# A change to a kernel

A Trainium2 kernel in raw Bass. Each change is traced through the code before it is run; then its result is given, and at the end why.

## The inputs

From the reference program:

~~~python
D_MODEL = 1024
BATCH = 1
SEQ = 512
DEPTH = 2
HEAD_DIM = 64
N_GROUP_HEADS = 4
GROUP_WIDTH = N_GROUP_HEADS * HEAD_DIM
MIX_WIDTH = 4 * GROUP_WIDTH
MLA_Q_RANK = 256
MLA_KV_RANK = 128
MLA_NOPE = 64
MLA_ROPE = 32
MLA_V = 64
SWA_KV_HEADS = 2
SWA_WINDOW = 128
IDX_HEADS = 8
IDX_DIM = 32
DSA_TOPK = 256
FOX_HEADS = 4
D_FF = 4 * D_MODEL
ROPE_THETA = 10000.0
Q_BLOCK = 128
EPS = 1e-6
IN_SPLITS = (
    MLA_Q_RANK, MLA_KV_RANK, MLA_ROPE,
    GROUP_WIDTH, SWA_KV_HEADS * HEAD_DIM, SWA_KV_HEADS * HEAD_DIM,
    GROUP_WIDTH, GROUP_WIDTH, GROUP_WIDTH, IDX_HEADS * IDX_DIM, IDX_DIM, IDX_HEADS,
    GROUP_WIDTH, GROUP_WIDTH, GROUP_WIDTH, FOX_HEADS,
)
IN_WIDTH = sum(IN_SPLITS)
DEPTH_2 = 1
DN_HEADS = 8
DN_DK = 128
DN_DV = 128
DN_QK_WIDTH = DN_HEADS * DN_DK
DN_WIDTH = DN_HEADS * DN_DV
CONV_K = 4
CHUNK = 64
DIL_CONFIGS = ((128, 1), (512, 4), (2048, 16))
HEADS_PER_GROUP = 4
ATTN_HEADS = HEADS_PER_GROUP * len(DIL_CONFIGS)
ATTN_HEAD_DIM = 64
def setup_inputs(seed=0):
    out = dict(first_inputs(seed))
    for name, value in second_inputs(seed + 1).items():
        if name != "x":
            out[name + "_2"] = value
    return out
def setup_inputs(seed=0):
    import zlib
    import numpy as np
    out = dict(_drawn_inputs(seed))
    spreads = {}
    factors = {'mla_q_norm': 8.0,
     'mla_kv_norm': 5.834,
     'swa_sinks': 8.0,
     'fox_b_f': 2.816,
     'norm_w_2': 6.739,
     'ada_b_2': 7.878,
     'a_log_2': 2.984,
     'dn_norm_w_2': 8.0,
     'final_norm_w_2': 2.79}
    for name, (base, spread) in spreads.items():
        noise = np.random.default_rng([zlib.crc32(name.encode()), seed]).standard_normal(out[name].shape)
        drawn = base * np.exp(spread * noise) if base else spread * noise
        out[name] = __import__('jax').numpy.asarray(drawn.astype(out[name].dtype))
    for name, factor in factors.items():
        out[name] = (out[name] * factor).astype(out[name].dtype)
    return out
~~~

## The kernel

This version passes the check below. Parts that the changes do not touch are left out, as marked.

~~~python
import itertools
from contextlib import ExitStack, contextmanager
import numpy as np
import concourse.bass as bass
from concourse import mybir
F32 = mybir.dt.float32
F32R = mybir.dt.float32r
BF16 = mybir.dt.bfloat16
ACT = mybir.ActivationFunctionType
ALU = mybir.AluOpType
AX_X = mybir.AxisListType.X
P = 128
S = 512
D = 1024
# ... lines 15 to 53 left out
class WeightRing:
    def __init__(self, nc, ctx):
# ... lines 56 to 59 left out
        self.split = ctx.enter_context(nc.semaphore("weights_split"))
# ... lines 61 to 109 left out
    def sems(self):
        return self.landed + [self.rounded, self.split, self.items_done]
# ... lines 112 to 116 left out
def stage(nc, names):
    with ExitStack() as ctx:
        sems = [ctx.enter_context(nc.semaphore(n)) for n in names.split()]
        yield sems
        clear(nc, sems)
class Part:
    def __init__(self, nc, ctx):
        self.nc, self.ctx, self.block, self.made = nc, ctx, None, []
    def sems(self, prefix, names):
        made = [self.ctx.enter_context(self.nc.semaphore(f"{prefix}_{n}")) for n in names.split()]
        self.made += made
        return made
# ... lines 129 to 144 left out
def spread(ap, axis, n):
    ap = ap.unsqueeze(axis)
    shape = list(ap.shape)
    shape[axis] = n
    return ap.broadcast_to(shape)
Q_NORM, KV_NORM, PER_LAYER = 0, 2, 4
def opening(part, nc, sb, psum, weights, x, operand, small, a):
    ident = sb("ident", [P, P])
# ... lines 153 to 162 left out
    conv_cols = sb("conv_cols", [P, CONV * 3 * H])
# ... lines 164 to 167 left out
    with ExitStack() as ctx:
        early = ctx.enter_context(nc.sbuf_tensor("early_root", [P, 1], F32))
        window = ctx.enter_context(nc.sbuf_tensor("window", [P, 2 * P], F32))
# ... lines 171 to 174 left out
        sems, block = part.sems("opening", TAIL_SEMS + " filled cleared masked formed gains_landed vectors_landed others_landed "
                                "vectors_turned stored halved sinks_turned x_landed_0 x_landed_1 x_landed_2 x_landed_3"), part.block
        filled, cleared, masked, formed, gains_landed, vectors_landed, others_landed, vectors_turned, stored, halved = sems[-15:-5]
# ... lines 178 to 296 left out
TAIL_SEMS = ("gain_landed tile_done summed gated squared totalled rooted renormed squared_again rooted_again scaled turned "
             "high_rows low_rows tail_own")
class Norm:
    def __init__(self, psum, x, weights, ident, eps, small, work, operand, sems, again=None, ident_half=None):
        self.ident_half = ident_half
        self.SLOTS, self.TURNS = work.shape[1] - 1, 2
        self.psum, self.x, self.weights, self.ident, self.eps = psum, x, weights, ident, eps
        self.rows, self.gain, self.operand = work[:, 0:self.SLOTS, :], work[:, self.SLOTS, :], operand
# ... lines 305 to 366 left out
    def bank(self, t, b):
# ... lines 368 to 403 left out
        psum, weights = self.psum, self.weights
# ... lines 405 to 411 left out
        psum, weights = self.psum, self.weights
# ... lines 413 to 442 left out
    def add(self, dve, c, t, end, gate=None):
# ... lines 444 to 465 left out
        weights, end = self.weights, start + 2 * per_half
# ... lines 467 to 488 left out
        weights, end = self.weights, start + 2 * per_half
# ... lines 490 to 511 left out
def attention(block, psum, jobs, stores, ident, ident_half, probs, probs_t, stats, sems, besides=None, ready={},
              freed=None, turns_ready=(), values_ready=(), held=None, fill=None):
    (scored, found, shifted, powered, inverted, normed, turned, copied_act, copied_dve, valued, stored, stored_low,
     dve_own, besides_done, sink_shifted, sink_powered) = sems
# ... lines 516 to 524 left out
    def _(pe):
        def scores(p):
            pair = (2 * p, 2 * p + 1)
# ... lines 528 to 554 left out
        def values(p):
# ... lines 556 to 558 left out
            pair = (2 * p, 2 * p + 1)
# ... lines 560 to 594 left out
        own = Chain(dve, dve_own)
# ... lines 596 to 714 left out
ATTENTION_SEMS = ("scored found shifted powered inverted normed turned copied_act copied_dve valued stored stored_low "
                  "dve_own besides_done sink_shifted sink_powered")
def product_by_tokens(pe, psum, bank, weights, lhs, n_items, chunks, written=None, k=0):
# ... lines 718 to 729 left out
def product_by_channels(pe, psum, banks, weights, pair, chunks, written=None, ready=(), between=None):
# ... lines 731 to 736 left out
        for h, bank in enumerate(banks):
# ... lines 738 to 756 left out
class OutputProducts:
# ... lines 758 to 760 left out
        self.per_half, self.weights, self.lhs, self.psum, self.x = per_half, weights, lhs, psum, x
        self.block, self.ident, self.gain, self.scaled_rows, self.junk = part.block, ident, gain, scaled, junk
        self.operand = operand
# ... lines 764 to 792 left out
    def bank(self, c, t):
# ... lines 794 to 805 left out
        weights, k = self.weights, 0
# ... lines 807 to 837 left out
        out, high = (self.operand[:, 4 * c:4 * c + 4, j, t * P:(t + 1) * P] for j in (1, 0))
# ... lines 839 to 861 left out
        start, per_half, weights = self.start, self.per_half, self.weights
# ... lines 863 to 928 left out
def layers(nc, psum, x, operand, weights, consts, vectors, plans, small, besides_last, a, first, opened, begin):
    ident, ones, causal, (ident_half, causal_half, window), gate_forms, eps = consts
    all_gains, all_sinks, all_forget_bias = vectors
    table_rows = nc.inline_tensor(tables(), name="position_tables")
    for l, (_, n_out, n_down) in enumerate(plans):
        lay = ExitStack()
        def sb(name, shape, ctx=lay, dtype=F32):
            return ctx.enter_context(nc.sbuf_tensor(f"{name}_{l}", shape, dtype))
# ... lines 937 to 940 left out
        with opened if l == 0 else ExitStack() as whole:
            layer = first if l == 0 else whole.enter_context(part(nc))
            with ExitStack() as mix:
# ... lines 944 to 963 left out
                with ExitStack() as ctx:
                    jobs = layer_jobs(turned, values, gates, kept, causal_half, window, sinks)
                    n_jobs = len(jobs)
                    stores = [(pair[:, 0, :], lambda bank: bank, pair[:, 1, :]) for pair in lhs]
                    sems = layer.sems(f"mix_{l}", ATTENTION_SEMS)
                    scored, powered, stored_low = sems[0], sems[3], sems[11]
# ... lines 970 to 975 left out
                              sb("stats", [P, 5, n_jobs], ctx), sems,
# ... lines 977 to 1031 left out
    def __init__(self, psum, weights, turned_x, hidden, n, work, start, sems, summed=None):
        self.summed = summed
        self.psum, self.weights, self.turned_x, self.hidden, self.n, self.start = psum, weights, turned_x, hidden, n, start
        flat = work[:].rearrange("p r d -> p (r d)").rearrange("p (b s) -> p b s", s=S)
        self.relu, self.square = flat[:, 0:self.B], flat[:, self.B:2 * self.B]
        self.rectified, self.squared, self.rounded, self.low = sems
# ... lines 1038 to 1049 left out
        weights, B = self.weights, self.B
# ... lines 1051 to 1079 left out
def mlp(part, prefix, output, psum, x, weights, operand, hidden, n, work, per_half, ident, ident_half, eps, small, gain_row,
# ... lines 1081 to 1089 left out
    sems, block, input_ready = part.sems(prefix, names), part.block, (output.low_rows, 2 * T)
    rectified_1, squared_1, high_1, low_1, summed_1, masked = sems[n_tail:n_tail + 6]
    rectified, squares_done, high, low, biases_landed, rows_ready, columns_ready, bias_own = sems[-8:]
# ... lines 1093 to 1237 left out
def front(part, prefix, psum, weights, operand, turned, values, lat, gates, chosen, gains, forget_bias, gate_forms, small, ident, ident_half, causal,
# ... lines 1239 to 1268 left out
    sems, block, held = part.sems(prefix, names), part.block, {}
# ... lines 1270 to 1499 left out
        own = Chain(dve, dve_own)
# ... lines 1501 to 1597 left out
    def _(pool):
        own = Chain(pool, pool_own)
# ... lines 1600 to 1614 left out
        pool.wait_ge(squared, 2 * T)
        pool.tensor_copy(spread_f.rearrange("p t (h c) -> p t h c", h=4),
                         spread(lat[:, :, LATENT_W - 4:LATENT_W], 3, 32)).then_inc(repeated, 1)
# ... lines 1618 to 1644 left out
def layer_jobs(turned, values, gates, chosen, causal, window, sinks):
    jobs = []
    for group in JOB_ORDER:
        for pair in range(2):
# ... lines 1649 to 1687 left out
H = 8
CONV = 4
# ... lines 1690 to 1692 left out
GROUPS = 3
DILATION = (1, 4, 16)
def second_masks(decay_mask, level_masks, window_incl_half, residues_half, window_incl, residues):
    def build(pool, own):
# ... lines 1697 to 1711 left out
        keep(window_incl[:], [[-1, 2 * P]], P, 1, MASKED)
        keep(residues[:], [[-1, P]], 0, 1, MASKED)
        keep(residues[:].rearrange("p (j w) -> p j w", w=32), [[32, 4], [0, 32]], 31, -1, MASKED)
# ... lines 1715 to 1721 stand in the diff
    exps, lasts, restart, split = scratch
    sums, inverse_square, root = (scratch_cols for scratch_cols in tok_cols[1])
    cols = tok_cols[0]
# ... lines 1725 to 1729 left out
    tiles = [k_t[:, h, :] for h in range(H)] + [q_t[:, h, :] for h in range(H)] + [v_t[:, h, :] for h in range(H)]
    filters = list(range(H, 2 * H)) + list(range(H)) + list(range(2 * H, 3 * H))
    def tokens(dst, h):
        return dst[:, :, h * P:(h + 1) * P]
# ... lines 1734 to 1743 stand in the diff
            sp.dma_start(x_kept[:], x[:]).then_inc(x_stored, 16)
            weights.send(sp, end)
            sp.wait_ge(x_stored, 16)
        @block.tensor
        def _(pe):
            w = weights.take(pe)
            for k in range(KD):
                mm = product(pe, psum[0:2 * H, ROWS, :], [w[j][:, k, :] for j in (0, 1)],
                             [turned_x[:, k, j, :] for j in (0, 1)], start=(k == 0), stop=(k == KD - 1))
            weights.used(mm)
            def turn(c):
# ... lines 1755 to 1762 left out
                if c // H == 1:
                    pe.wait_ge(squared, c + 1)
# ... lines 1765 to 1771 left out
            def turn_rows():
                pe.wait_ge(decays_ready, 3)
                pe.wait_ge(beta_ready, 1)
# ... lines 1775 to 1785 left out
                mm.then_inc(rows_turned, 1)
# ... lines 1787 to 1795 left out
            for j in range(N - LAG, N):
                turn(j)
                keep_busy(pe, psum[:, 0, :], ident_half, 24)
                if j == N - LAG + 1:
                    pe.wait_ge(beta_scaled, 1)
                    pe.transpose(psum[0:T * H, ROWS, 0:P], cols[:, 0].rearrange("p t h -> p (t h)"), ident[:]
                                 ).then_inc(beta_turned, 1)
        @block.scalar
        def _(act):
            def evict(c):
# ... lines 1806 to 1808 left out
                act.activation(tokens(k_tok if c < H else v_tok, c % H), by_token(psum[:, TB[c % len(TB)], :]),
                               ACT.Copy).then_inc(evicted, 1)
            def gates(c):
# ... lines 1812 to 1815 left out
                if c == 1:
                    act.wait_ge(rows_read, 2)
                    act.activation(soft[:, 1, :], soft[:, 1, :], ACT.Ln).then_inc(rows_log, 1)
# ... lines 1819 to 1824 stand in the diff
                    act.wait_ge(inverse_ready, 1)
                    act.activation(root, inverse_square[:, 0], ACT.Sqrt).then_inc(root_ready, 1)
                    act.activation(cols[:, 6].rearrange("p t h -> p (t h)"), inverse_square[:, 1], ACT.Sqrt,
# ... lines 1828 to 1833 stand in the diff
                    gates(c)
                    if c % 2 == 0:
                        act.wait_ge(weights.items_done, start + c + 2)
                    if c >= 3:
                        act.wait_ge(activated, c - 2)
                    act.activation(before[:, c % 3, 3:3 + S], psum[:, c % NB, :], ACT.Copy).then_inc(copied, 1)
# ... lines 1840 to 1847 left out
        def _(dve):
            own = Chain(dve, row_own)
            col_own = Chain(dve, cols_own)
            def part(ap, a):
                return ap.rearrange("p (n a c) -> p n a c", a=2, c=half)[:, :, a, :]
            def gates(c):
# ... lines 1854 to 1865 left out
                if c == 2:
                    dve.wait_ge(rows_log, 1)
# ... lines 1868 to 1879 left out
                    dve.tensor_tensor(lasts[:, 2 * T:3 * T], first, second, ALU.add).then_inc(lasts_ready, 1)
                    dve.tensor_tensor(exps[:, 1, :].rearrange("p (n c) -> p n c", c=CH), spread(second, 2, CH),
                                      split.rearrange("p (n c) -> p n c", c=CH), ALU.subtract).then_inc(lasts_ready, 1)
                if c == LAG + 2:
                    dve.wait_ge(rows_turned, 1)
# ... lines 1885 to 1889 left out
                if c == 2 * H + REDUCE:
                    dve.wait_ge(reduced, 2 * H)
                    col_own(dve.tensor_scalar(sums, sums, EPS, None, ALU.add))
                    dve.reciprocal(inverse_square, sums).then_inc(inverse_ready, 1)
                if c == 2 * H + REDUCE + 2:
                    dve.wait_ge(root_ready, 2)
# ... lines 1896 to 1898 left out
                    dve.tensor_tensor(cols[:, 2], cols[:, 2], cols[:, 0], ALU.mult).then_inc(beta_scaled, 1)
            def reduce(c):
# ... lines 1901 to 1905 left out
                else:
                    dve.wait_ge(squared, c + 1)
                    src = squares[c % NSQ]
                dve.tensor_reduce(out, by_token(src), AX_X, ALU.add).then_inc(reduced, 1)
            dve.memset(before[:, :, 0:3], 0.0).then_inc(zeroed, 1)
            weights.low(dve, start - 1)
            own_taps = Chain(dve, zeroed)
            own_taps.n = 1
            for c in range(N):
# ... lines 1915 to 1919 left out
                own_taps(dve.tensor_scalar(acc, b[:, 0:S], conv_cols[:, f:f + 1], None, ALU.mult))
                for j in (1, 2):
                    own_taps(dve.scalar_tensor_tensor(out=acc, in0=b[:, j:j + S], scalar=conv_cols[:, 24 * j + f:24 * j + f + 1],
                                                      in1=acc, op0=ALU.mult, op1=ALU.add))
                dve.scalar_tensor_tensor(out=b[:, 3:3 + S], in0=b[:, 3:3 + S], scalar=conv_cols[:, 72 + f:73 + f], in1=acc,
                                         op0=ALU.mult, op1=ALU.add).then_inc(convolved, 1)
                if REDUCE <= c < REDUCE + 2 * H:
                    reduce(c - REDUCE)
            dve.wait_ge(beta_turned, 1)
# ... lines 1929 to 1936 stand in the diff
                else:
                    pool.wait_ge(activated, c + 1)
                    src = by_token(tiles[c])
# ... lines 1940 to 1943 left out
                pool.tensor_tensor(by_token(squares[c % NSQ]), src, src, ALU.mult).then_inc(squared, 1)
# ... lines 1945 to 1958 left out
def delta_order():
# ... lines 1960 to 1963 left out
    order += "base base dense base dense".split() * 10 + "dense dense base turn back".split() + ["dense"] * 10
    unit = "level scan dense level dense scan level dense dense level dense level dense reload".split()
    late = "level scan dense level dense scan level dense level dense level dense reload".split()
# ... lines 1967 to 1973 stand in the diff
    decs, vb, inverse_t = (y, lms[1]), eg, blocks
    G, HG = 2, 4
    N = T * G
    NH = H
# ... lines 1978 to 1984 left out
    def column(hh):
        return slice(hh * P, (hh + 1) * P)
# ... lines 1987 to 1990 left out
    def attn(i):
        t, g = i // G, i % G
        return k_t[:, HG * g:HG * (g + 1), t * P:(t + 1) * P]
# ... lines 1994 to 1997 left out
    with stage(nc, "beta_out beta_in formed argued decayed exp_ready lower_ready attn_ready q_decayed blocks_out "
# ... lines 1999 to 2008 left out
        def _(sp):
            def out():
                for t in range(T):
                    if t == 0:
                        for c in range(T):
                            sp.dma_start(beta_rows[NB * c:NB * (c + 1)].rearrange("b h i -> h b i"),
                                         beta_t[c * NH:(c + 1) * NH].rearrange("h (b i) -> h b i", b=NB)).then_inc(beta_out, 16)
                    sp.wait_ge(lower_ready, G * (t + 1))
                    for b in range(NB):
                        sp.dma_start(block_rows[NB * t + b].rearrange("h j i -> j h i"),
                                     diagonal(lt[:, t * NH * P:(t + 1) * NH * P], b)).then_inc(blocks_out, 16)
# ... lines 2020 to 2053 left out
            def spill(c):
                sp.wait_ge(evicted, c + 1)
                sp.dma_start(spilled[c], staging[:, c % SLOTS, :]).then_inc(spilled_slot[c % SLOTS], 16)
# ... lines 2057 to 2071 left out
        def _(pe):
            def form():
                for i in range(N):
                    t, g = i // G, i % G
                    tile = slice(t * P, (t + 1) * P)
                    bank = 3 * (i % 2)
                    if i >= 2:
                        pe.wait_ge(attn_ready, i - 1)
# ... lines 2080 to 2086 stand in the diff
                        pe.matmul(psum[:, bank + 1, column(hh)], k_t[:, h, tile], k_t[:, h, tile], start=True, stop=True)
                        mm = pe.matmul(psum[:, bank + 2, column(hh)], k_t[:, h, tile], q_t[:, h, tile], start=True, stop=True)
                    mm.then_inc(formed, 1)
                    yield
            def level():
                for i in range(N):
                    t, g = i // G, i % G
                    at = NH * P // G * g
                    for lv in range(2):
                        j = 2 * i + lv
                        pe.wait_ge(level_ready, j + 1)
                        if lv == 0:
# ... lines 2099 to 2102 left out
                            else:
                                pe.wait_ge(stored, i)
# ... lines 2105 to 2131 left out
            def scan():
                def read(i):
                    t, g = i // G, i % G
                    tile = slice(t * P, (t + 1) * P)
                    pe.wait_ge(stored, i + 1)
# ... lines 2137 to 2146 left out
                def products_of(i):
# ... lines 2148 to 2150 left out
                    else:
                        pe.wait_ge(stored, i + 1)
# ... lines 2153 to 2194 left out
        def _(act):
            def form():
                for i in range(N):
                    t, g = i // G, i % G
                    bank, dec = 3 * (i % 2), decs[i % 2]
# ... lines 2200 to 2210 left out
            def turn():
                act.wait_ge(inverted, 1)
                act.activation(matrix(inverse_t), matrix(inverse).rearrange("p r c -> p c r"), ACT.Copy).then_inc(inverse_turned, 1)
# ... lines 2214 to 2261 left out
        def _(dve):
# ... lines 2263 to 2265 left out
            def form():
                for i in range(N):
                    t, g = i // G, i % G
                    bank, dec = 3 * (i % 2), decs[i % 2]
# ... lines 2270 to 2319 left out
            def scan():
                for i in range(N):
                    t, g = i // G, i % G
                    c = slice(HG * P * g, HG * P * (g + 1))
                    if t:
                        dve.wait_ge(read_state, i - 1)
                        dve.tensor_tensor(v_tok[:, t, c], v_tok[:, t, c], psum[:, READ, :], ALU.subtract).then_inc(u_ready, 1)
# ... lines 2327 to 2348 left out
        def _(pool):
            def decay_queries(i):
# ... lines 2351 to 2354 left out
                pool.tensor_tensor(q_t[:, hs, tile], q_t[:, hs, tile], heads(eg), ALU.mult).then_inc(q_decayed, 1)
            def operands(i):
# ... lines 2357 to 2374 left out
                pool.tensor_tensor(heads(slot(i)), kk, spread(tok_cols[:, 2, t, hs], 2, P), ALU.mult).then_inc(k_ready, 1)
                pool.wait_ge(k_ready, i + 1)
                pool.tensor_tensor(kk, kk, spread(tok_cols[:, 3, t, hs], 2, P), ALU.mult).then_inc(k_decayed, 1)
# ... lines 2378 to 2381 left out
def row_gate_products(part, psum, weights, pair, pair_ready, merged, gate_ready, bank_free):
    start = weights.taken
    end = start + KD
    times_done, = part.sems("rows", "times_done")
# ... lines 2386 to 2415 left out
def second_items(w_in, w_proj_a, w_proj_b, w_out):
    one = lambda w: w.rearrange("o r c -> (o r) c")
    win, wa, wb, wout = (one(w) for w in (w_in, w_proj_a, w_proj_b, w_out))
    KB = wb.shape[0] // P
# ... lines 2420 to 2426 left out
    return items + out_items, n_conv, len(out_items), KB
def second_part(nc, psum, x, turned_x, weights, consts, vectors, masks, plan, small, out, a):
    ident, ones, causal, (ident_half, causal_half, window), gate_forms, eps = consts
    cols, conv_cols, head_vecs, gate_row, silu_c = vectors
    decay_mask, level_masks, window_incl_half, residues_half = masks
    _, n_conv, n_out, KB = plan
    n_conv += weights.taken
    with ExitStack() as all2:
        def sb(name, shape, ctx=all2, dtype=F32):
            return ctx.enter_context(nc.sbuf_tensor(name, shape, dtype))
        qk = sb("qk", [P, 2 * H, S])
        v_tok = sb("v_tok", [P, T, D])
        x_kept = nc.dram_tensor("x_kept", [P, T, D], F32, kind="Internal")
        spilled = nc.dram_tensor("spilled", [2 * H + KB, P, S], F32, kind="Internal")
        q_t, k_t = qk[:, 0:H, :], qk[:, H:2 * H, :]
        scratch = v_tok[:].rearrange("p t d -> p (t d)").rearrange("p (k s) -> p k s", k=H)
        with ExitStack() as conv:
            decay_rows = sb("decay_rows", [H, S], conv)
# ... lines 2445 to 2456 stand in the diff
                                      x[:, 3, :].rearrange("p (i s) -> p i s", i=2)) for i in range(2)],
                                     sb("soft", [H, 2, S], c2), sb("sigmoids", [2 * H, S], c2)[:],
                                     (x[0:H, 0, :].rearrange("p (a s) -> p a s", a=2), x[0:H, 2, 0:4 * T], x[0:H, 1, 0:S],
                                      x[0:H, 1, S:2 * S])), n_conv, (x, x_kept))
                flat_x, flat_v = (b[:].rearrange("p a c -> p (a c)") for b in (x, v_t))
                work = (flat_x, sb("inverse_rows", [P, D], ctx)[:],
                        sb("inverse_cols", [P, D], ctx)[:], flat_v[:, 2560:3072], flat_v[:, 3072:3584],
                        (flat_v[:, 3584:4096], sb("lower_64", [P, 512], ctx)[:]),
# ... lines 2465 to 2471 stand in the diff
                          ("inverse_out", [BLOCKS, H, SIZE, SIZE]), ("inverse_t_out", [BLOCKS, H, SIZE, SIZE]))), 2 * H + KB)
        merged = scratch
        with ExitStack() as ctx:
            y_pair = sb("y_pair", [P, KD, 2, S], ctx, F32R)
            q = sb("q_dilated", [P, KB, S], ctx)
            stats = sb("stats_2", [P, 5, 2 * GROUPS * 2 * T], ctx)
            y = x[:].rearrange("p t d -> p (t d)").rearrange("p (c s) -> p c s", s=S)[:, 0:KB, :]
            k = k_t[:, 0:KB, :]
            v = q_t.rearrange("p c s -> p (c s)")[:, 0:T * KB * P].rearrange("p (t c) -> p t c", t=T)
            with part(nc) as merge:
                stored, v_stored, low, gate_ready = projected_and_gated(
                    merge, psum, weights, turned_x, v_tok, q_t, y_pair, merged, k_t.rearrange("p c s -> p (c s)"), spilled, cols,
# ... lines 2484 to 2496 stand in the diff
                    n_out // 2, a["final_norm_w_2"].rearrange("(o d) -> o d", o=1), gate_row, qk[:, 0:2, :], out)
PROJECT_ORDER = ("dense dense gated dense gated dense gated dense gated dense gated dense gated dense gated dense gated dense gated "
                 "dense gated dense dense dense dense dense gated dense dense dense").split()
def projected_and_gated(part, psum, weights, operand, o_tok, z, y_pair, gate_a, junk, spilled, cols, ident, o_stats, v_t, q, k, v, C):
    base = weights.taken
    pairs = 3 * C // 2
    N_STATS = T * H
    order = PROJECT_ORDER
    found = [(dst[:, c, :], c // 2) for dst in (v_t, q, k) for c in range(C)]
    def by_head(ap):
        return ap.rearrange("p (h c) -> p h c", h=H)
    (z_landed, gate_landed, stored, o_squared, o_mean, o_root, o_own, o_scaled, z_ready, turned, gated, high, low, v_turned,
     v_stored, gate_ready) = part.sems("heads", "z_landed gate_landed stored o_squared o_mean o_root o_own o_scaled z_ready "
# ... lines 2510 to 2512 left out
    def _(sp):
        sp.dma_start(z, spilled[0:H].rearrange("c p s -> p c s")).then_inc(z_landed, 16)
        def dense():
            for d in range(2 * pairs):
                weights.send(sp, base + d + 1)
                if d == 12:
                    sp.wait_ge(turned, H)
                    sp.dma_start(gate_a, spilled[H:2 * H].rearrange("c p s -> p c s")).then_inc(gate_landed, 16)
# ... lines 2521 to 2523 left out
    def _(pe):
        def dense():
            for p in range(pairs):
                if p >= 2:
                    pe.wait_ge(stored, 2 * (p - 1))
# ... lines 2529 to 2537 left out
        def gated_steps():
# ... lines 2539 to 2552 left out
            pe.wait_ge(stored, C)
# ... lines 2554 to 2565 left out
    def _(act):
        def dense():
            for p in range(pairs):
                for i in range(2):
                    weights.high(act, base + 2 * p + i)
                    if i:
# ... lines 2572 to 2574 left out
                        for h in range(2):
                            dst, g = found[2 * p + h]
                            act.activation(in_order(dst, g), permuted(psum[:, 2 * (p % 2) + h, :], g),
                                           ACT.Copy).then_inc(stored, 1)
                    yield
        def gated_steps():
# ... lines 2581 to 2590 left out
            act.wait_ge(z_landed, 16)
            for h in range(H):
                act.activation(z[:, h, :], z[:, h, :], ACT.Silu).then_inc(z_ready, 1)
            yield
            for half in range(2):
                yield
                for h in range(4 * half, 4 * half + 4):
                    act.wait_ge(gated, h + 1)
                    act.activation(y_pair[:, h, 0, :], z[:, h, :], ACT.Copy).then_inc(high, 1)
                yield
            act.wait_ge(low, H)
            for c in range(C):
# ... lines 2603 to 2605 left out
                act.activation(v[:, :, c * P:(c + 1) * P], psum[:, 4 + c % 4, :].rearrange("p (t c) -> p t c", t=T),
                               ACT.Copy).then_inc(v_stored, 1)
# ... lines 2608 to 2614 left out
    def _(dve):
        own = Chain(dve, o_own)
# ... lines 2617 to 2620 left out
        def gated_steps():
# ... lines 2622 to 2628 left out
            for t in range(T):
                o = by_head(o_tok[:, t, :])
                dve.tensor_tensor(o, o, spread(o_stats[:, 3, t * H:(t + 1) * H], 2, P), ALU.mult).then_inc(o_scaled, 1)
            yield
            for half in range(2):
                for h in range(4 * half, 4 * half + 4):
                    dve.wait_ge(turned, h + 1)
                    dve.wait_ge(z_ready, h + 1)
# ... lines 2637 to 2639 left out
                for h in range(4 * half, 4 * half + 4):
                    dve.wait_ge(high, h + 1)
                    dve.tensor_tensor(y_pair[:, h, 1, :], z[:, h, :], y_pair[:, h, 0, :].bitcast(F32),
                                      ALU.subtract).then_inc(low, 1)
                yield
        woven(order, dense=dense(), gated=gated_steps())
    return stored, v_stored, low, gate_ready
def dilated_attention(part, ready, freed, psum, q, k, v, y, stats, C, window_incl, causal, residues, ident, ident_half, sb):
    jobs = []
    for g in range(GROUPS):
        for pair in range(2):
            for b, i in itertools.product(range(T), (2 * pair, 2 * pair + 1)):
                c = 2 * g + i // 2
                r = 64 * (i % 2)
                blocks = [b] if g else list(range(max(b - 1, 0), b + 1))
                w = len(blocks) * P
                keys = slice(blocks[0] * P, (b + 1) * P)
                mask = (window_incl[:, 2 * P - w:2 * P], causal[:], residues[:])[g]
                jobs.append(Job([(q[r:r + 64, c, b * P:(b + 1) * P], k[r:r + 64, c, keys])], w, mask, 64 ** -0.5,
                                [v[:, kb, c * P + r:c * P + r + 64] for kb in blocks]))
    stores = [(permuted(y[:, c, :], c // 2), lambda bank, g=c // 2: in_order(bank, g), None)
              for c in range(C)]
    sems = part.sems("dilated", ATTENTION_SEMS)
# ... lines 2663 to 2676 stand in the diff
    def _(sp):
        sp.wait_ge(*scores_done)
        sp.dma_start(z, spilled_z.rearrange("c p s -> p c s")).then_inc(z_landed, 16)
        weights.send(sp, base + KD)
        sp.wait_ge(z_landed, 16)
    @block.tensor
    def _(pe):
        def dense():
            for p in range(KD // 2):
                if p == 0:
                    pe.wait_ge(*powers_done)
                if p >= 2:
                    pe.wait_ge(stored, 2 * (p - 1))
# ... lines 2690 to 2698 left out
        def merge():
            yield
            pe.wait_ge(dve_own, 1)
            for g in range(GROUPS):
                for b in range(T):
                    src = stats[:, 3, 16 * g + b:16 * g + b + 13:4]
# ... lines 2705 to 2710 left out
                        out = out[:, 4 * b:4 * b + 4, :]
                    mm = pe.transpose(out, src, ident[:])
            mm.then_inc(turned, 1)
# ... lines 2714 to 2726 stand in the diff
    @block.scalar
    def _(act):
        def dense():
            for p in range(KD // 2):
                for i in range(2):
                    weights.high(act, base + 2 * p + i)
                    if i:
                        act.wait_ge(weights.items_done, base + 2 * p + 2)
                        for h in range(2):
                            act.activation(gate_b[:, 2 * p + h, :], psum[:, 2 * (p % 2) + h, :],
                                           ACT.Sigmoid).then_inc(stored, 1)
                    yield
        def merge():
            act.activation(stats[:, 2, :], stats[:, 1, :], ACT.Ln).then_inc(logged, 1)
            act.wait_ge(z_landed, 16)
            for c in range(C):
# ... lines 2743 to 2752 stand in the diff
                act.wait_ge(weighed, c + 1)
                act.activation(y_pair[:, c, 0, :], y[:, c, :], ACT.Copy).then_inc(high, 1)
            yield
        woven(order, dense=dense(), merge=merge())
    @block.vector
    def _(dve):
        own = Chain(dve, dve_own)
# ... lines 2760 to 2763 left out
        def merge():
            dve.wait_ge(logged, 1)
            by_head = [stats[:, i, :].rearrange("p (a b c) -> p a b c", b=T, c=2) for i in (2, 0)]
# ... lines 2767 to 2774 stand in the diff
                own(dve.tensor_copy(lse[:, g, :], psum[0:4, 4 + g, :]))
            own(dve.tensor_tensor(top[:, 0, :], lse[:, 0, :], lse[:, 1, :], ALU.max))
            own(dve.tensor_tensor(top[:, 0, :], top[:, 0, :], lse[:, 2, :], ALU.max))
            for g in range(GROUPS):
                own(dve.tensor_tensor(lse[:, g, :], lse[:, g, :], top[:, 0, :], ALU.subtract))
            yield
            yield
            dve.wait_ge(powered, 1)
            own(dve.tensor_tensor(top[:, 0, :], lse[:, 0, :], lse[:, 1, :], ALU.add))
            own(dve.tensor_tensor(top[:, 0, :], top[:, 0, :], lse[:, 2, :], ALU.add))
            own(dve.reciprocal(top[:, 1, :], top[:, 0, :]))
            for g in range(GROUPS):
# ... lines 2787 to 2792 stand in the diff
                                  ALU.subtract).then_inc(low, 1)
            for c in range(C):
                if c == 3:
                    yield
                dve.wait_ge(spread_done, c + 1)
                dve.wait_ge(weighted, c + 1)
                dve.tensor_tensor(y[:, c, :], y[:, c, :], psum[:, 4 + c % 4, :], ALU.mult).then_inc(weighed, 1)
                if c:
                    rest(c - 1)
            rest(C - 1)
            yield
# ... lines 2804 to 2809 stand in the diff
    return stored, weighed, low, weighted
def merged_and_last_products(part, gate_stored, banks_weighed, y_low, z_weighted, psum, weights, y_pair, C, gate_b, merged, operand, x, x_kept, ident, eps, small, work, per_half,
                             gain_row, gate_row, products, out):
    start = weights.taken
    last = start + KD
    sems = part.sems("last", TAIL_SEMS + " x_landed gate_taken merged_done high low out_landed")
    block = part.block
    x_landed, gate_taken, merged_done, high, low, out_landed = sems[-6:]
    tail = Residual(psum, x, weights, ident, eps, small, work, None, sems[:-6])
    @block.sync
    def _(sp):
        weights.send(sp, start + 1)
        sp.wait_ge(y_low, C)
        sp.dma_start(x[:], x_kept[:]).then_inc(x_landed, 16)
        weights.send(sp, last)
        sp.wait_ge(z_weighted, C)
# ... lines 2826 to 2832 left out
    def _(pe):
        for c in range(0, KD, 2):
            if c < 4:
                pe.wait_ge(gate_stored, 6 + c)
            else:
                pe.wait_ge(banks_weighed, C)
# ... lines 2839 to 2841 left out
    def _(act):
        def round_merged(c):
            act.wait_ge(merged_done, c + 1)
            act.activation(operand[:, c, 0, :], merged[:, c, :], ACT.Copy).then_inc(high, 1)
# ... lines 2846 to 2853 left out
    def _(dve):
        def rest(c):
            dve.wait_ge(high, c + 1)
            dve.tensor_tensor(operand[:, c, 1, :], merged[:, c, :], operand[:, c, 0, :].bitcast(F32),
                              ALU.subtract).then_inc(low, 1)
        for c in range(KD):
            weights.low(dve, start + c)
            dve.wait_ge(weights.items_done, start + 2 * (c // 2) + 2)
            dve.tensor_tensor(gate_b[:, c, :], psum[:, c, :], gate_b[:, c, :], ALU.mult).then_inc(gate_taken, 1)
            dve.wait_ge(gate_taken, c + 1)
            dve.tensor_tensor(merged[:, c, :], merged[:, c, :], gate_b[:, c, :], ALU.add).then_inc(merged_done, 1)
# ... lines 2865 to 2870 left out
def program(nc, a, out):
    with ExitStack() as ctx:
        def sb(name, shape, dtype=F32, ctx=ctx):
            return ctx.enter_context(nc.sbuf_tensor(name, shape, dtype))
        psum = ctx.enter_context(nc.psum_tensor("psum", [P, 8, 512], F32))
        x = sb("x_stream", [P, T, D])
        weights = WeightRing(nc, ctx)
# ... lines 2878 to 2880 left out
        weights.restart([i for plan in plans for i in plan[0]] + plan_2[0])
        operand = sb("operand", [P, KD, 2, S], F32R)
# ... lines 2883 to 2918 left out
~~~

## The check

Each version is built for the chip and then run in the instruction-level simulator with its race detector on. The run must end, and the outputs must be finite and agree with the reference within bounds. A version can fail by a data race, a semaphore race, a deadlock, NaN or inf, wrong values, a read of memory that it has not written, or a refusal by the build. The simulator fills memory that was never written with NaN and refuses most reads of bytes that still belong to an earlier tile. The race detector takes semaphore waits and drains, with what follows from them, as order. Queue order serves between TensorE's matmuls and transposes, except in the row-tile case below; on another engine it does not order a compute instruction's write after an earlier compute instruction's read, whatever the distance. It also counts as data races, when nothing orders them, two engines on one PSUM bank and 32-partition quadrant, reads included; two matmuls from different row tiles of one tiling mode into one bank and quadrant; and two Pool instructions in which different Q7 cores both read or both write the same 16 partitions, the cores being counted from each operand's start partition. A wait on an engine's compute instruction covers its earlier compute instructions. Most reads of SBUF or PSUM bytes last written under another tensor's name are refused, padding included.

## Change 1, to the kernel above

~~~diff
--- before.py
+++ after.py
@@ -1715,7 +1715,7 @@
         own(pool.tensor_copy(window_incl_half[:], window_incl[:]))
         own(pool.tensor_copy(residues_half[:], residues[:]))
     return build
-def convolved_heads(nc, psum, weights, turned_x, q_t, k_t, v_t, k_tok, v_tok, decay, beta_t, tok_cols, last_decay, conv_cols,
+def convolved_heads(nc, psum, weights, turned_x, q_t, k_t, v_t, k_tok, v_tok, decay, decay_pair, pick_head, beta_t, tok_cols, last_decay, conv_cols,
                     head_vecs, ident, ident_half, work, end, keep):
     before, sums_of_taps, squares, soft, sigmoids, scratch = work
     x, x_kept = keep
@@ -1734,10 +1734,10 @@
     def by_token(bank):
         return bank.rearrange("p (t c) -> p t c", t=T)
     with stage(nc, "x_stored zeroed copied convolved activated turned evicted squared reduced row_own rows_read rows_exp rows_log "
-                   "beta_ready lasts_ready decays_ready rows_turned cols_own inverse_ready root_ready beta_scaled beta_turned "
+                   "beta_ready lasts_ready decays_ready decay_high decay_low rows_turned cols_own inverse_ready root_ready beta_scaled beta_turned "
                    "beta_copied") as (
             x_stored, zeroed, copied, convolved, activated, turned, evicted, squared, reduced, row_own, rows_read, rows_exp,
-            rows_log, beta_ready, lasts_ready, decays_ready, rows_turned, cols_own, inverse_ready, root_ready, beta_scaled,
+            rows_log, beta_ready, lasts_ready, decays_ready, decay_high, decay_low, rows_turned, cols_own, inverse_ready, root_ready, beta_scaled,
             beta_turned, beta_copied), nc.Block() as block:
         @block.sync
         def _(sp):
@@ -1819,6 +1819,7 @@
                     act.activation(sigmoids, psum[0:2 * H, ROWS, :], ACT.Sigmoid).then_inc(beta_ready, 1)
                 if c == 3:
                     act.wait_ge(lasts_ready, 2)
+                    act.activation(decay_pair[0:H], decay, ACT.Copy).then_inc(decay_high, 1)
                     for ap in (exps[:, 0, :], exps[:, 1, :], lasts[:, 2 * T:3 * T]):
                         act.activation(ap, ap, ACT.Exp).then_inc(decays_ready, 1)
                 if c == 2 * H + REDUCE + 1:
@@ -1828,6 +1829,7 @@
                                    scale=1.0 / P).then_inc(root_ready, 1)
             weights.high(act, start - 1)
             act.wait_ge(zeroed, 1)
+            act.wait_ge(decay_low, 1)
             for c in range(N + 1):
                 if c < N:
                     weights.high(act, start + c + 1)
@@ -1929,8 +1931,16 @@
             dve.tensor_copy(beta_t, psum[0:T * H, ROWS, 0:P]).then_inc(beta_copied, 1)
         @block.gpsimd
         def _(pool):
+            pool.memset(decay_pair.bitcast(F32), 0.0).then_inc(decay_low, 1)
+            pool.tensor_tensor(pick_head, ident[0:32 + H, 0:H], ident[0:32 + H, 32:32 + H], ALU.add).then_inc(decay_low, 1)
             pool.wait_ge(x_stored, 16)
             for c in range(2 * H):
+                if c == 2:
+                    pool.wait_ge(decay_high, 1)
+                    pool.wait_ge(squared, c)
+                    pool.tensor_tensor(decay_pair[32:32 + H], decay, decay_pair[0:H].bitcast(F32),
+                                       ALU.subtract).then_inc(decay_low, 1)
+                    pool.wait_ge(decay_low, 3)
                 if c < H:
                     pool.wait_ge(evicted, c + 1)
                     src = tokens(k_tok, c)
@@ -1967,7 +1977,7 @@
     for i in range(G_UNITS):
         order += [step for step in (unit if i < G_UNITS - 5 else late) if step != "scan" or i]
     return order + ["scan", "scan"]
-def delta(nc, psum, weights, turned_x, spilled, staging, q_t, k_t, k_tok, v_tok, decay_rows, beta_t, tok_cols, last_decay,
+def delta(nc, psum, weights, turned_x, spilled, staging, q_t, k_t, k_tok, v_tok, decay_pair, pick_head, beta_t, tok_cols, last_decay,
           decay_mask, level_masks, ident, work, scratch, n_dense):
     lt, x_m, x_t, y, eg, lms, state, blocks, inverse, outer, beta = work
     beta_rows, block_rows, inverse_out, inverse_t_out = scratch
@@ -2080,7 +2090,7 @@
                         pe.wait_ge(exp_ready, i - 1)
                     for hh in range(HG):
                         h = HG * g + hh
-                        pe.matmul(psum[:, bank, column(hh)], ident[0:NH, h:h + 1].broadcast_to([NH, P]), decay_rows[:, tile],
+                        pe.matmul(psum[:, bank, column(hh)], pick_head[:, h:h + 1].broadcast_to([32 + NH, P]), decay_pair[:, tile],
                                   start=True, stop=True)
                     for hh in range(HG):
                         h = HG * g + hh
@@ -2445,12 +2455,14 @@
             beta_t = sb("beta_turned_rows", [T * H, P], conv)
             tok_cols = sb("tok_cols", [P, 7, T, H], conv)
             last_decay = sb("last_decay", [P, H, 2 * T], conv)
+            rounded_decay = sb("rounded_decay", [32 + H, S + H], conv, F32R)
+            decay_pair, pick_head = rounded_decay[:, 0:S], rounded_decay[:, S:S + H]
             with ExitStack() as ctx:
                 v_t = sb("v_t", [P, H, S], ctx)
                 k_tok = sb("k_tok", [P, T, D], ctx)
                 with ExitStack() as c2:
                     sums = sb("head_sums", [P, 5, T * H], c2)
-                    convolved_heads(nc, psum, weights, turned_x, q_t, k_t, v_t, k_tok, v_tok, decay_rows[:], beta_t[:],
+                    convolved_heads(nc, psum, weights, turned_x, q_t, k_t, v_t, k_tok, v_tok, decay_rows[:], decay_pair, pick_head, beta_t[:],
                                     (tok_cols, (sums[:, 0:2], sums[:, 2:4], sums[:, 4])), last_decay, conv_cols, head_vecs, ident,
                                     ident_half,
                                     (sb("before", [P, 3, S + 3], c2), sb("tap_sums", [P, 2, S], c2), [b[:, i, :] for b in (sb("squares", [P, 2, S], c2),
@@ -2465,7 +2477,7 @@
                         flat_v[:, 1536:2560].rearrange("p (h c) -> p h c", h=H),
                         sb("blocks", [P, SIZE * SIZE], ctx)[:], sb("block_inverse", [P, SIZE * SIZE], ctx)[:],
                         sb("outer", [P, 256], ctx)[:], sb("block_beta", [P, SIZE], ctx)[:])
-                delta(nc, psum, weights, turned_x, spilled, v_t[:, 0:3, :], q_t, k_t, k_tok, v_tok, decay_rows, beta_t, tok_cols,
+                delta(nc, psum, weights, turned_x, spilled, v_t[:, 0:3, :], q_t, k_t, k_tok, v_tok, decay_pair, pick_head, beta_t, tok_cols,
                       last_decay, decay_mask, level_masks, ident, work,
                       tuple(nc.dram_tensor(name, shape, F32, kind="Internal") for name, shape in (
                           ("beta_rows", [BLOCKS, H, SIZE]), ("block_rows", [BLOCKS, H, SIZE, SIZE]),
@@ -2484,13 +2496,14 @@
                     ident, sb("o_stats", [P, 4, T * H], ctx), y, q, k, v, KB)
                 times_done = row_gate_products(merge, psum, weights, y_pair, (low, H), merged, gate_ready,
                                                ((v_stored, KB), (v_stored, KB), (stored, 3 * KB), (stored, 3 * KB)))
-                scores_done, powers_done = dilated_attention(
+                scores_done, powers_done, scores_turned = dilated_attention(
                     merge, {0: ((stored, 3 * KB), (v_stored, KB))}, (times_done, (KD - 2, KD)), psum, q, k, v, y, stats, KB,
                     window_incl_half, causal_half, residues_half, ident, ident_half, sb)
                 with ExitStack() as c2:
                     gate_stored, banks_weighed, y_low, z_weighted = gate_and_merge_weights(
-                        merge, scores_done, powers_done, psum, weights, turned_x, q_t, k, spilled[2 * H:2 * H + KB], y, y_pair,
-                        stats, sb("lse", [4, GROUPS, S], c2), sb("top", [4, 2, S], c2), sb("pair", [4, 2, P], c2), ident, KB)
+                        merge, scores_done, powers_done, scores_turned, psum, weights, turned_x, q_t, k, spilled[2 * H:2 * H + KB], y, y_pair,
+                        stats, q[0:4, 0:GROUPS, :], q[0:4, GROUPS:GROUPS + 2, :], sb("lse_pair", [36, GROUPS, S], c2, F32R)[:],
+                        sb("pair", [36, 2, P], c2, F32R)[:], ident, KB)
                 merged_and_last_products(
                     merge, gate_stored, banks_weighed, y_low, z_weighted, psum, weights, y_pair, KB, q_t, merged, turned_x, x,
                     x_kept, ident, eps, small, qk[:].rearrange("p n s -> p (n s)")[:, D:6 * D].rearrange("p (r d) -> p r d", d=D),
@@ -2663,14 +2676,14 @@
     with ExitStack() as c2:
         attention(part.block, psum, jobs, stores, ident, ident_half, sb("probs2", [P, 8, 2 * P], c2),
                   sb("probs_t2", [P, 4, 2 * P], c2), stats, sems, None, ready, freed)
-    scored, powered = sems[0], sems[3]
-    return (scored, len(jobs)), (powered, len(jobs))
+    scored, powered, turned = sems[0], sems[3], sems[6]
+    return (scored, len(jobs)), (powered, len(jobs)), (turned, len(jobs))
 GATE_ORDER = "dense merge dense merge dense merge dense merge dense merge dense merge dense merge dense".split()
-def gate_and_merge_weights(part, scores_done, powers_done, psum, weights, operand, gate_b, z, spilled_z, y, y_pair, stats, lse, top, pair, ident, C):
+def gate_and_merge_weights(part, scores_done, powers_done, scores_turned, psum, weights, operand, gate_b, z, spilled_z, y, y_pair, stats, lse, top, lse_pair, pair, ident, C):
     base = weights.taken
     order = GATE_ORDER
-    (z_landed, stored, logged, z_ready, weighted, turned, dve_own, summed_lse, powered, spread_done, weighed, high,
-     low) = part.sems("merge", "z_landed stored logged z_ready weighted turned dve_own summed_lse powered spread_done "
+    (z_landed, stored, logged, z_ready, weighted, turned, dve_own, summed_lse, lse_high, zeroed, powered, spread_done, weighed, high,
+     low) = part.sems("merge", "z_landed stored logged z_ready weighted turned dve_own summed_lse lse_high zeroed powered spread_done "
                       "weighed high low")
     block = part.block
     @block.sync
@@ -2714,13 +2727,13 @@
             yield
             yield
             yield
-            pe.wait_ge(summed_lse, 1)
+            pe.wait_ge(summed_lse, 2)
             for c in range(C):
                 if c == 3:
                     yield
                 if c >= 4:
                     pe.wait_ge(weighed, c - 3)
-                pe.matmul(psum[:, 4 + c % 4, :], pair[:, c % 2, :], lse[:, c // 2, :], start=True, stop=True
+                pe.matmul(psum[:, 4 + c % 4, :], pair[:, c % 2, :], lse_pair[:, c // 2, :], start=True, stop=True
                           ).then_inc(spread_done, 1)
             yield
         woven(order, dense=dense(), merge=merge())
@@ -2743,10 +2756,13 @@
                 act.activation(z[:, c, :], z[:, c, :], ACT.Silu).then_inc(z_ready, 1)
             yield
             yield
-            act.wait_ge(dve_own, 3 + GROUPS + 2 + GROUPS)
+            act.wait_ge(dve_own, 5 + GROUPS + 2 + GROUPS)
             act.activation(lse[:], lse[:], ACT.Exp).then_inc(powered, 1)
             yield
             yield
+            act.wait_ge(summed_lse, 1)
+            act.wait_ge(zeroed, 2)
+            act.activation(lse_pair[0:4], lse[:], ACT.Copy).then_inc(lse_high, 1)
             for c in range(C):
                 if c == 3:
                     yield
@@ -2767,8 +2783,10 @@
             own(dve.tensor_tensor(stats[:, 3, :].rearrange("p (a c b) -> p a b c", b=T, c=2), by_head[0], by_head[1],
                                   ALU.subtract))
             for j in range(2):
-                own(dve.tensor_copy(pair[:, j, :].rearrange("p (a c) -> p a c", a=2),
-                                    spread(ident[0:4, 2 * j:2 * j + 2], 2, 64)))
+                dve.wait_ge(zeroed, 1)
+                for r in (0, 32):
+                    own(dve.tensor_copy(pair[r:r + 4, j, :].rearrange("p (a c) -> p a c", a=2),
+                                        spread(ident[r:r + 4, r + 2 * j:r + 2 * j + 2], 2, 64)))
             yield
             dve.wait_ge(turned, 1)
             for g in range(GROUPS):
@@ -2787,6 +2805,8 @@
                 product_done = dve.tensor_tensor(lse[:, g, :], lse[:, g, :], top[:, 1, :], ALU.mult)
             product_done.then_inc(summed_lse, 1)
             yield
+            dve.wait_ge(lse_high, 1)
+            dve.tensor_tensor(lse_pair[32:36], lse[:], lse_pair[0:4].bitcast(F32), ALU.subtract).then_inc(summed_lse, 1)
             def rest(c):
                 dve.wait_ge(high, c + 1)
                 dve.tensor_tensor(y_pair[:, c, 1, :], y[:, c, :], y_pair[:, c, 0, :].bitcast(F32),
@@ -2804,6 +2824,9 @@
         woven(order, dense=dense(), merge=merge())
     @block.gpsimd
     def _(pool):
+        pool.wait_ge(*scores_turned)
+        pool.memset(pair.bitcast(F32), 0.0).then_inc(zeroed, 1)
+        pool.memset(lse_pair.bitcast(F32), 0.0).then_inc(zeroed, 1)
         for c in range(C):
             pool.wait_ge(z_ready, c + 1)
             pool.tensor_tensor(y[:, c, :], y[:, c, :], z[:, c, :], ALU.mult).then_inc(weighted, 1)
~~~

### Trace

1. Hunks in order.
- `convolved_heads` gains `decay_pair`, `pick_head` and the semaphores `decay_high`, `decay_low`.
- ScalarE, `c == 3`: Copy of `decay` into `decay_pair[0:H]`; `act.wait_ge(decay_low, 1)` before the loop.
- Pool: memset of `decay_pair`, add into `pick_head`, and at `c == 2` a subtract into `decay_pair[32:40]`.
- `delta`: the head-picking matmul becomes K = 40 with float32r operands.
- New `rounded_decay` [40, 520] F32R; `decay_pair` is columns 0:512, `pick_head` 512:520.
- `lse` and `top` move into `q[0:4, 0:3]` and `q[0:4, 3:5]`; new `lse_pair` [36, 3, 512]; `pair` grows to [36, 2, 128], both F32R.
- `dilated_attention` also returns `turned`; semaphores `lse_high`, `zeroed` are new.
- TensorE waits `summed_lse` 2 and reads `lse_pair`.
- ScalarE: `dve_own` count 3 becomes 5; Copy into `lse_pair[0:4]`.
- VectorE: four `pair` copies, subtract into `lse_pair[32:36]`.
- Pool: wait on `scores_turned`, two memsets.

2. `decay_low` counts. The memset gives 1, the add 2, the subtract 3, all from Pool. Can `act.wait_ge(decay_low, 1)` be met by the add instead of the memset? Both increments come from one queue, and the GPSIMD page of the Trainium skill has an instruction complete only when all eight cores are done, each core taking its instructions in turn. Value 1 is the memset, so the ScalarE write to `decay_pair[0:8]` follows it. `pool.wait_ge(decay_low, 3)` names the subtract.

3. The memset and the add stand side by side with no wait. The memset writes columns 0:512 and reads nothing. The add writes columns 512:520 of partitions 0:40 from the same start partition 0, so core k writes chunk k in both. The bytes are disjoint and the cores agree.

4. The Pool subtract is the shifted access: its inputs start at partition 0 and its output at partition 32, so core 0, counted from the operand's start, writes partitions 32:48, which core 2 wrote in the memset and in the add. Is it ordered after both?
- Memset: `decay_low` 1, then ScalarE's Copy, `decay_high` 1, then `pool.wait_ge(decay_high, 1)`. Ordered.
- Add: `pool.wait_ge(squared, c)` with c = 2 waits on Pool's own squares for c = 0 and 1, issued after the add; a wait on an engine's compute instruction covers its earlier compute instructions.
- Later Pool writes to `squares` (core 2 on partitions 32:48) stand behind `pool.wait_ge(decay_low, 3)`.
Reads: core 0 reads partitions 0:16, as in every neighbour. The cross-core rule is met on both sides.

5. Deadlock in this stage? `decay_high` needs `lasts_ready` 2 at ScalarE trip 3, which VectorE raises at its trip 2 from `rows_log`, raised at ScalarE trip 1. Neither printed line depends on `squared` ≥ 3. Pool's c = 0 and 1 need `evicted` 1 and 2, which ScalarE produces without Pool's third square. `decay_low` 1 comes before any Pool wait. No cycle appears.

6. Who writes `decay` before the Copy? The Copy follows `act.wait_ge(lasts_ready, 2)`, which covers all VectorE work of trip 2 up to the second increment. The line that writes `decay` is left out. The stage closes before `delta` reads `decay_pair`.

7. Values in `delta`. `pick_head[p, h] = ident[p, h] + ident[p, 32 + h]` is 1 at p = h and p = 32 + h. The matmul gives high[h] + low[h], where low = decay − high; rows 8:32 are zero in both operands, and all 40 rows are written under the name `rounded_decay`. The sum reproduces `decay`. Both operands are F32R, start at partition 0, and the output keeps its bank and columns.

8. Legality of the F32R writes. The passing code writes F32R from ScalarE and VectorE (`y_pair`). New here are Pool `tensor_tensor` outputs of type F32R and fp32 memsets over bytes that an F32R matmul then reads. The Trainium skill does not say whether the build accepts either, so this stays open. The back end's partition check, stated in the VectorE page, compares the start partitions of SBUF inputs: Pool add 0 and 0, Pool subtract 0 and 0, VectorE subtract `lse` 0 and `lse_pair[0:4]` 0. Single-input copies start at 0 or 32 on both sides.

9. `lse` and `top` inside `q`. C = 6 follows from `c = 2 * g + i // 2` with three groups, so slices 0:3 and 3:5 fit. The last readers of `q` are TensorE's score matmuls. The first writer is `dve.tensor_copy(lse[:, g, :], ...)` behind `dve.wait_ge(turned, 1)`, raised by a later TensorE transpose, which covers the earlier matmuls. The bytes keep the name `q_dilated`.

10. Aliasing of `lse_pair` and `pair`. `dilated_attention` is handed the outer `sb`, and its context `c2` closes, so the new tensors can land on `probs2` (8 × 256 × 4 = 8192 bytes). They need 3 × 512 × 4 = 6144 plus 2 × 128 × 4 = 1024, 7168 bytes, which fits within that size; the allocator's placement is not printed. `probs2` is written under `powered`/`normed` and last read by the transposes counted on `turned`. `pool.wait_ge(*scores_turned)` asks for 48, the job count. Whether `turned` rises once per job is in left-out lines; `scored` and `powered` use the same count. If it does, all reads of `probs2` precede the memsets. Both tensors are fully memset under their own names. Space shrinks here from 10 KiB plus 1 KiB to 7 KiB; `rounded_decay` adds 2080 bytes in the other scope.

11. Pool neighbours in the merge. The two memsets start at partition 0, then `y *= z` starts at 0: same core per chunk. `pair` is written by VectorE after `zeroed` 1; `lse_pair[0:4]` by ScalarE after `zeroed` 2; `lse_pair[32:36]` after `lse_high` 1, which follows `zeroed` 2.

12. `dve_own`: 1 subtract + 4 copies = 5, then 3 copies, 2 maxes, 3 subtracts = 13, equal to 5 + 3 + 2 + 3. TensorE's `dve_own` ≥ 1 is still the stats subtract. `summed_lse`: 1 from the last product, 2 from the subtract; TensorE's wait for 2 covers the `pair` copies, and through `lse_high` the ScalarE Copy.

13. Order in the fifth merge step. ScalarE: `summed_lse` 1, Copy, then `weighed` c + 1. VectorE: `lse_high`, subtract, then `spread_done`. TensorE: `summed_lse` 2, matmuls. The chain runs one way. ScalarE's Copy and VectorE's subtract only read `lse`, after its last write. `pair[32 + i]` takes `ident[32 + i, 32 + 2j ...]`, the same selector as rows 0:4, so the product is high + low.

14. Weighing. No printed line shows a race, a miscount or an unwritten read. The riskiest new access is the Pool subtract into `decay_pair[32:40]`, closed before by `pool.wait_ge(squared, c)` and after by `pool.wait_ge(decay_low, 3)`. What remains is a possible build refusal over F32R on Pool or over space, and the unseen count of `turned`. The forecast is a pass.

Verdict before the run: it passes the check (chance of passing: 66 in 100).

### Result

The version passed the check. It also gave the right result on a Trainium2 chip.

## Why change 1 passed

A near version failed with a data race:

~~~text
RaceCondition: Serialization hazard (Pool instruction with Q7 core 2 writing SBUF partitions 32-47 then Pool instruction with Q7 core 0 writing SBUF partitions 32-47): the earlier instruction is Pool instruction #233 and engine Pool is only synchronized with Pool instructions through #230 when the current instruction issues; two Q7 cores both reading, or both writing, the same 16 SBUF partitions at the same time can corrupt data and hang the Pool engine (seen on trn2 hardware). Make the Pool engine wait for the earlier instruction's completion before it issues the current one.
Earlier instruction:
[cut]
~~~

From that version to this one:

~~~diff
--- before.py
+++ after.py
@@ -1938,6 +1938,8 @@
                 if c == 2:
                     pool.wait_ge(decay_high, 1)
+                    pool.wait_ge(squared, c)
                     pool.tensor_tensor(decay_pair[32:32 + H], decay, decay_pair[0:H].bitcast(F32),
                                        ALU.subtract).then_inc(decay_low, 1)
+                    pool.wait_ge(decay_low, 3)
                 if c < H:
                     pool.wait_ge(evicted, c + 1)
~~~

The riskiest place is the Pool subtract into `decay_pair[32:32 + H]`. Its output starts at partition 32 and, with cores counted from the operand's start partition, core 0 writes partitions 32-47. Its Pool neighbours start at partition 0, so there core 2 writes those partitions: the memset, the add into `pick_head` and the products into `squares[c % NSQ]`.

The deciding rule comes from the check and the message: two Q7 cores may not both write the same 16 partitions unordered, whatever the columns. The Trainium skill's GPSIMD page states that consecutive Pool instructions are no barrier between cores. On trn2 this has been seen to corrupt data and hang the engine, as the message says; no chip run of the near version is shown.

In the near version, `pool.wait_ge(decay_high, 1)` alone stood before the subtract. It orders the memset, through ScalarE's `act.wait_ge(decay_low, 1)`, and no later Pool instruction. The message matches: core 2 then core 0, synchronized through #230, earlier instruction #233. After the memset come the add and two squares, so #233 is likely the square of trip 1.

`pool.wait_ge(squared, c)` at c = 2 waits for both squares and covers the add. `pool.wait_ge(decay_low, 3)` holds back the square of trip 2, the reverse order; a version lacking only that wait is not run.

The trace in hindsight. Step 4 decided it: it named the shifted subtract and both waits, though it gave the add as what `squared` guards and did not count the two earlier squares, the second likely the reported #233, as writers of partitions 32-47. The result settles step 8's doubts (F32R outputs on Pool, fp32 memsets under an F32R matmul build and give right values), the space question, and whether step 10's `turned` reaches 48. Steps 5, 6, 9 and 10 rested on what is not printed: the lines ahead of the printed increments of `evicted` and `lasts_ready`, the writer of `decay`, the score matmuls, the increments of `turned` and the placement over `probs2`.

To carry over. When a change adds a Pool instruction whose output starts at a different partition than its Pool neighbours' outputs, list every earlier and later Pool writer of the same 16 partitions, in any tensor or column. Check for a completion wait on the nearest one before it and a wait on it before the next.
